# A change to a kernel

A Trainium2 kernel in Tile for eight cores. Each change is traced through the code before it is run; then its result is given, and at the end why.

## The inputs

From the reference program:

~~~python
D_MODEL = 1024
BATCH = 1
SEQ = 2048
DEPTH = 1
HEAD_DIM = 64
D_MIX = D_MODEL
D_RWKV = D_MIX // 2
D_FOX = D_MIX - D_RWKV
H_RWKV = D_RWKV // HEAD_DIM
H_FOX = D_FOX // HEAD_DIM
DECAY_LORA = 64
AAA_LORA = 64
Q_BLOCK = 128
NORM_EPS = 1e-6
GN_EPS = 64e-5
RW_COLS = 3 * D_RWKV + DECAY_LORA + AAA_LORA
FOX_COLS = 3 * D_FOX + H_FOX
GATE_COLS = D_MIX
D_IN_PROJ = RW_COLS + FOX_COLS + GATE_COLS
kernel_name = "hymba_rwkv7_fox_hybrid"
_first_inputs = setup_float32
_narrow_inputs = setup_float32
~~~

The reference program's inputs, by name, type and shape, before any split over the cores:

~~~text
x: bfloat16 [1, 2048, 1024]
norm_g: bfloat16 [1, 1024]
w_in: bfloat16 [1, 1024, 4232]
rw_mu: bfloat16 [1, 1664]
rw_w_up: bfloat16 [1, 64, 512]
rw_w0: bfloat16 [1, 512]
rw_a_up: bfloat16 [1, 64, 512]
rw_a0: bfloat16 [1, 512]
rw_k_k: bfloat16 [1, 512]
rw_k_a: bfloat16 [1, 512]
rw_r_k: bfloat16 [1, 8, 64]
rw_gn_g: bfloat16 [1, 512]
rw_gn_b: bfloat16 [1, 512]
fox_q_g: bfloat16 [1, 64]
fox_k_g: bfloat16 [1, 64]
fox_b_f: bfloat16 [1, 8]
w_out: bfloat16 [1, 1024, 1024]
final_g: bfloat16 [1024]
~~~

## The kernel

This version passes the check below.

~~~python
import math
from itertools import zip_longest
import numpy as np
import ml_dtypes
import concourse.bass as bass
import concourse.tile as tile
from concourse import mybir
F32 = mybir.dt.float32
BF = mybir.dt.bfloat16
ACT = mybir.ActivationFunctionType
ALU = mybir.AluOpType
AX = mybir.AxisListType
GROUPS = [list(range(8))]
NEG = -1.0e30
def input_shard_spec():
    every = ("core_a", "core_b", "hbm")
    spec = {nm: (None, every) for nm in ("rw_w0", "rw_a0", "rw_k_k", "rw_k_a", "rw_gn_g", "rw_gn_b")}
    spec["rw_r_k"] = (None, every, None)
    spec["rw_w_up"] = (None, None, every)
    spec["rw_a_up"] = (None, None, every)
    return spec
def _constants():
    i = np.arange(128)
    eye = np.eye(128)
    same = (i[:, None] // 64) == (i[None, :] // 64)
    s = (i % 64)[:, None]
    t = np.arange(64)[None, :]
    cols = {}
    cols["ident"] = eye
    cols["ones"] = same * 1.0
    cols["mq"] = np.where(i[None, :] > i[:, None], NEG, 0.0)
    cols["mk"] = np.where(i[None, :] < i[:, None], NEG, 0.0)
    cols["swap"] = np.roll(eye, 64, axis=1)
    cols["center"] = eye - same / 64.0
    strict = (s < t) * 1.0
    incl = (s <= t) * 1.0
    cols["m4"] = np.concatenate([strict, incl, strict, incl], 1)
    cols["eye2"] = (t == s) * 1.0
    def level(row, col, l):
        return ((row >> (l + 1)) == (col >> (l + 1))) & (((row >> l) & 1) == 1) & (((col >> l) & 1) == 0)
    cols["l0"] = level(s, t, 0) * 1.0
    for l in range(6):
        cols["lt%d" % l] = level(t, s, l) * 1.0
    where, at, parts = {}, 0, []
    for k, v in cols.items():
        where[k] = (at, v.shape[1])
        at += v.shape[1]
        parts.append(v)
    return np.concatenate(parts, 1).astype(np.float32), where
def kernel(tc, ins, outs):
    nc = tc.nc
    out = outs[0]
    x = ins["x"]
    w_in = ins["w_in"]
    const_np, where = _constants()
    ncol = const_np.shape[1]
    ctab = nc.inline_tensor(const_np.astype(ml_dtypes.bfloat16), name="ctab")
    ftab_np = np.zeros((128, 144), np.float32)
    ftab_np[0:8, 0:8] = np.triu(np.ones((8, 8)), 1)
    ftab_np[0:8, 8:16] = 1.0
    i128 = np.arange(128)
    ftab_np[:, 16:144] = (i128[:, None] % 64) == (i128[None, :] % 64)
    ftab = nc.inline_tensor(ftab_np, name="ftab")
    WARM = 12
    mtab_np = np.ones((8, 4), np.float32)
    mtab_np[0, 0] = 0.0
    mtab = nc.inline_tensor(mtab_np, name="mtab")
    from contextlib import ExitStack
    with ExitStack() as es:
        cp = es.enter_context(tc.sbuf_pool(name="cp", bufs=1))
        wk = es.enter_context(tc.sbuf_pool(name="wk", bufs=2))
        pa = es.enter_context(tc.psum_pool(name="pa", bufs=4))
        psc = es.enter_context(tc.psum_pool(name="psc", bufs=3))
        po = es.enter_context(tc.psum_pool(name="po", bufs=1))
        hpb = es.enter_context(tc.sbuf_pool(name="hpb", bufs=1))
        mid = tc.sbuf_pool(name="mid", bufs=1)
        mp_ = mid.__enter__()
        def T2(name):
            return mp_.tile([128, 1024], BF, name=name)
        early = tc.sbuf_pool(name="early", bufs=1)
        ep_ = early.__enter__()
        def PA(shape=(128, 512), dt=F32):
            return pa.tile(list(shape), dt, name="pa_t", tag="pa")
        def SC(shape=(128, 512), dt=F32):
            return psc.tile(list(shape), dt, name="ps_t", tag="ps")
        pid = nc.partition_id()
        E_ = mybir.EngineType
        man0 = tc.manual_schedule(engines={E_.PE, E_.Activation, E_.DVE, E_.Pool, E_.SP})
        man0.__enter__()
        hp = [hpb.tile([128, 8, 8, 128], BF, name="hp%d" % b, tag="hp%d" % b) for b in range(2)]
        hl = hpb.tile([128, 8, 2, 2, 64], BF, name="hl", tag="hl")
        f_all = cp.tile([8, 256], F32, name="f_all")
        cm0 = tc.collective(replica_groups=GROUPS, shared_outs=[h[:] for h in hp] + [hl[:], f_all[:]], sems=4)
        cc = cm0.__enter__()
        idn = cp.tile([128, 256], BF, name="idn")
        consts = cp.tile([128, ncol - 256], BF, name="consts")
        def C(k):
            a, n = where[k]
            return idn[:, a:a + n] if a < 256 else consts[:, a - 256:a - 256 + n]
        xa = ep_.tile([128, 2, 1024], BF, name="xa")
        xe = ep_.tile([4, 1024], BF, name="xe")
        def load_x(eng, j, q):
            eng.dma_start(out=xa[q * 64:q * 64 + 64, j, :], in_=x[0, bass.ds(pid * 64 + (j * 2 + q) * 512, 64), :])
        def load_xe(eng, b):
            eng.dma_start(out=xe[b:b + 1, :], in_=x[0, bass.ds(pid * 64 + (b * 512 - 1) if b else (pid * 64 + 511) & 511, 1), :])
        ngr = cp.tile([8, 128], BF, name="ngr")
        rows = cp.tile([12, 64], BF, name="rows")
        wl = ep_.tile([128, 8, 136], BF, name="wl")
        wv = w_in[0].rearrange("(k p) c -> p k c", p=128)
        wt = cp.tile([128, 8, 512], BF, name="wt")
        xm = cp.tile([4, 1], F32, name="xm")
        bfv = cp.tile([8, 1], BF, name="bfv")
        nc.scalar.preload_act_table_set("exp_and_others")
        nc.scalar.dma_start(out=idn[:], in_=ctab[:, 0:256])
        nc.sync.dma_start(out=ngr[:], in_=ins["norm_g"][0, :].rearrange("(k p) -> k p", p=128))
        load_x(nc.sync, 0, 0)
        load_x(nc.scalar, 0, 1)
        nc.sync.dma_start(out=wl[:, :, 0:128], in_=wv[:, :, 1536:1664])
        load_x(nc.scalar, 1, 0)
        load_x(nc.sync, 1, 1)
        nc.scalar.dma_start(out=wl[:, :, 128:136], in_=wv[:, :, 3200:3208])
        load_xe(nc.gpsimd, 0)
        load_xe(nc.gpsimd, 1)
        load_xe(nc.gpsimd, 2)
        load_xe(nc.gpsimd, 3)
        nc.sync.dma_start(out=rows[3:5, :], in_=ins["rw_mu"][0, 1536:1664].rearrange("(i c) -> i c", i=2))
        nc.sync.dma_start(out=rows[0:3, :], in_=ins["rw_mu"][0, 0:1536].rearrange("(i c) -> i c", i=3)[:, bass.ds(pid * 64, 64)])
        nc.sync.dma_start(out=xm[:], in_=mtab[bass.ds(pid, 1), :].rearrange("o (p c) -> (o p) c", c=1))
        for n, nm in enumerate(("rw_k_k", "rw_k_a", "rw_r_k", "rw_w0", "rw_a0", "fox_q_g", "fox_k_g")):
            src = ins[nm][0, :, :] if nm == "rw_r_k" else ins[nm][0:1, :]
            (nc.sync if n % 2 else nc.gpsimd).dma_start(out=rows[5 + n:6 + n, :], in_=src)
        offs = [0, 512, 1024, 2688, 3208, 3720, 1664, 2176]
        def load_w(eng, s):
            eng.dma_start(out=wt[:, :, s * 64:s * 64 + 64], in_=wv[:, :, bass.ds(pid * 64 + offs[s], 64)])
        wup = cp.tile([128, 64], BF, name="wup")
        load_w(nc.sync, 1)
        load_w(nc.sync, 0)
        load_w(nc.sync, 2)
        nc.sync.dma_start(out=wup[0:64, :], in_=ins["rw_w_up"][0])
        nc.sync.dma_start(out=wup[64:128, :], in_=ins["rw_a_up"][0])
        nc.sync.dma_start(out=bfv[:], in_=ins["fox_b_f"][0, :].rearrange("(p o) -> p o", o=1))
        ft = cp.tile([128, 144], F32, name="ft")
        gnr = cp.tile([128, 2, 64], BF, name="gnr")
        eps6 = cp.tile([128, 5], F32, name="eps6")
        for i, v in enumerate((1e-6, 64e-5, -0.5, 10.0 * math.log(2.0), 1e-30)):
            nc.vector.memset(eps6[:, i:i + 1], v)
        qa = cp.tile([128, 2048], BF, name="qa")
        ka = cp.tile([128, 2048], BF, name="ka")
        nc.vector.memset(qa[64:128, :], 0.0)
        nc.vector.memset(ka[64:128, :], 0.0)
        nc.vector.memset(qa[64:67, :], 1.0)
        raw, mix = {}, {}
        for nm in ("r", "k", "v"):
            raw[nm] = mp_.tile([128, 2, 514], BF, name="raw_" + nm)
            nc.vector.memset(raw[nm][0:64, 0, 1:2], 0.0)
            mix[nm] = cp.tile([128, 1024], BF, name="mix_" + nm)
        vfs = cp.tile([128, 1024], BF, name="vfs")
        thw = mp_.tile([128, 16, 66], F32, name="thw")
        nc.vector.memset(thw[:, :, 0:2], 0.0)
        rst = mp_.tile([128, 8, 66], BF, name="rst")
        nc.vector.memset(rst[:], 1.0)
        nc.vector.memset(rst[:, :, 0:2], 0.0)
        tha = T2("tha")
        cs = mp_.tile([128, 16, 66], F32, name="cs")
        ep = mp_.tile([128, 16, 66], BF, name="ep")
        em = mp_.tile([128, 16, 64], BF, name="em")
        ar = cp.tile([128, 2, 16, 64], BF, name="ar")
        nb = cp.tile([128, 16, 64], BF, name="nb")
        kt = cp.tile([128, 16, 64], BF, name="kt")
        rp = cp.tile([128, 16, 64], BF, name="rp")
        ect = cp.tile([128, 16], F32, name="ect")
        kp = cp.tile([128, 1024], BF, name="kp")
        rh = cp.tile([128, 16, 2, 64], BF, name="rh")
        nbt = cp.tile([128, 16, 64], BF, name="nbt")
        ktt = cp.tile([128, 16, 64], BF, name="ktt")
        vt = cp.tile([128, 16, 64], BF, name="vt")
        va = cp.tile([128, 16, 65], BF, name="va")
        nc.vector.memset(va[:, :, 64:65], 2.0)
        am = cp.tile([128, 16, 4, 64], BF, name="am")
        wu = cp.tile([128, 16, 2, 64], BF, name="wu")
        rpr = cp.tile([128, 16, 64], BF, name="rpr")
        qq = cp.tile([128, 16, 64], BF, name="qq")
        one8 = mp_.tile([8, 4, 64], F32, name="one8")
        nc.vector.memset(one8[:], 1.0)
        nc.vector.memset(one8[:, :, 0:1], 0.0)
        cex = cp.tile([8, 8], F32, name="cex")
        nc.vector.memset(cex[:], 0.0)
        zt = cp.tile([128, 128], BF, name="zt")
        nc.vector.memset(zt[:], 0.0)
        pv = PA((128, 8), BF)
        nc.tensor.transpose(pv[:], ngr[:], C("ident")[0:8, 0:8])
        ng = cp.tile([128, 8], F32, name="ng")
        nc.vector.tensor_copy(ng[:], pv[:])
        ss = cp.tile([128, 3], F32, name="ss")
        rs = cp.tile([128, 3], F32, name="rs")
        rt = cp.tile([128, 3], F32, name="rt")
        own = [ep_.tile([128, 8, 128], BF, name="own%d" % b) for b in range(2)]
        own_l = ep_.tile([128, 2, 2, 64], BF, name="own_l")
        f_own = ep_.tile([8, 2, 2, 64], F32, name="f_own")
        bf32 = cp.tile([8, 1], F32, name="bf32")
        vec = cp.tile([128, 9], F32, name="vec")
        omu = cp.tile([128, 4], F32, name="omu")
        V = lambda i: vec[:, i:i + 1]
        he = ep_.tile([128, 8, 4], BF, name="he")
        pes = ep_.tile([128, 4], F32, name="pes")
        def norm_sq(n, src, i):
            sq = wk.tile([128, 1024], BF, name="sq", tag="sq", bufs=1)
            nc.scalar.activation(sq[0:n], src, ACT.Square, accum_out=ss[0:n, i:i + 1])
        def norm_rs(n, i):
            nc.vector.tensor_scalar(rt[0:n, i:i + 1], ss[0:n, i:i + 1], 1.0 / 1024, 1e-6, ALU.mult, ALU.add)
            nc.gpsimd.tensor_tensor(rs[0:n, i:i + 1], rt[0:n, i:i + 1], eps6[0:n, 2:3], ALU.pow)
        def own_scale(j):
            nc.vector.tensor_scalar_mul(xa[:, j, :], xa[:, j, :], rs[:, j:j + 1])
        def own_tr(j, k0):
            pt = PA((128, 4, 128), BF)
            for k in range(4):
                nc.tensor.transpose(pt[:, k, :], xa[:, j, (k0 + k) * 128:(k0 + k + 1) * 128], C("ident"))
            nc.vector.tensor_tensor(own[j][:, k0:k0 + 4, :], pt[:], ng[:, k0:k0 + 4].unsqueeze(2).to_broadcast([128, 4, 128]), ALU.mult)
        low_done = []
        def own_low(j):
            pl = PA((128, 2, 64))
            for k in range(8):
                nc.tensor.matmul(pl[:], wl[:, k, 0:128], own[j][:, k, :], start=(k == 0), stop=(k == 7))
            lm = wk.tile([128, 2, 64], F32, name="lm", tag="lm")
            nc.scalar.activation(lm[:], pl[:], ACT.Copy, scale=omu[:, 3:4])
            nc.vector.scalar_tensor_tensor(lm[:, :, 1:64], pl[:, :, 0:63], V(3), lm[:, :, 1:64], ALU.mult, ALU.add)
            nc.vector.scalar_tensor_tensor(lm[:, :, 0], pes[:, 2 * j:2 * j + 2], V(3), lm[:, :, 0], ALU.mult, ALU.add)
            nc.scalar.activation(own_l[0:64, j], lm[0:64], ACT.Tanh)
            low_done.append(nc.vector.tensor_copy(own_l[64:128, j], lm[64:128]))
        def own_f(j):
            pf = PA((8, 128))
            for k in range(8):
                nc.tensor.matmul(pf[:], wl[:, k, 128:136], own[j][:, k, :], start=(k == 0), stop=(k == 7))
            nc.vector.tensor_scalar_add(f_own[:, j], pf[:].rearrange("p (q t) -> p q t", q=2), bf32[:])
        norm_sq(128, xa[:, 0, :], 0)
        norm_sq(128, xa[:, 1, :], 1)
        norm_sq(4, xe[:], 2)
        norm_rs(128, 0)
        own_scale(0)
        own_tr(0, 0)
        norm_rs(128, 1)
        own_tr(0, 4)
        own_scale(1)
        norm_rs(4, 2)
        nc.vector.tensor_mul(rs[0:4, 2:3], rs[0:4, 2:3], xm[:])
        nc.vector.tensor_scalar_mul(xe[:], xe[:], rs[0:4, 2:3])
        pv = PA((128, 12))
        for h in range(2):
            nc.tensor.matmul(pv[h * 64:h * 64 + 64, :], rows[0:12, :], C("ident")[0:12, 0:12], start=True, stop=True)
        nc.vector.tensor_copy(vec[0:64, 3:4], pv[0:64, 3:4])
        nc.vector.tensor_copy(vec[64:128, 3:4], pv[64:128, 4:5])
        nc.vector.tensor_copy(vec[:, 0:3], pv[:, 0:3])
        nc.vector.tensor_copy(vec[:, 4:9], pv[:, 5:10])
        nc.vector.tensor_scalar(omu[:], vec[:, 0:4], -1.0, 1.0, ALU.mult, ALU.add)
        own_tr(1, 0)
        own_tr(1, 4)
        pt = PA((128, 8, 4), BF)
        for k in range(8):
            nc.tensor.transpose(pt[:, k, :], xe[:, k * 128:(k + 1) * 128], C("ident")[0:4, 0:4])
        nc.vector.tensor_tensor(he[:], pt[:], ng[:].unsqueeze(2).to_broadcast([128, 8, 4]), ALU.mult)
        ple = PA((128, 4))
        for k in range(8):
            nc.tensor.matmul(ple[:], wl[:, k, 0:128], he[:, k, :], start=(k == 0), stop=(k == 7))
        nc.vector.tensor_copy(pes[:], ple[:])
        own_low(0)
        own_low(1)
        gate_t = cp.tile([1, 64], BF, name="gate_t")
        nc.sync.dma_start(out=gate_t[:], in_=own_l[0:1, 1, 1, :])
        nc.sync.dma_start(out=consts[:], in_=ctab[:, 256:])
        nc.vector.tensor_copy(bf32[:], bfv[:])
        own_f(0)
        own_f(1)
        load_w(nc.sync, 6)
        load_w(nc.sync, 7)
        load_w(nc.sync, 3)
        load_w(nc.sync, 4)
        load_w(nc.sync, 5)
        nc.sync.dma_start(out=ft[:], in_=ftab[:])
        nc.sync.dma_start(out=gnr[:, 0, :], in_=ins["rw_gn_g"][0, :].partition_broadcast(128))
        nc.sync.dma_start(out=gnr[:, 1, :], in_=ins["rw_gn_b"][0, :].partition_broadcast(128))
        pt_ = cp.tile([128, 16, 2, 64], BF, name="pt_")
        H = cp.tile([128, 32, 64], BF, name="H")
        def send(b):
            return cc.remote_dma_broadcast_einops(
                hp[b][:].rearrange("p r k t -> p r (k t)"), own[b][:].rearrange("p k t -> p (k t)"),
                remote_sem=cc.sems[b], repeat="R p c -> S p R c")
        send(0)
        nc.gpsimd.memset(pt_[:], 0.0)
        nc.gpsimd.memset(H[:], 0.0)
        nc.gpsimd.memset(ka[64:70, :], 1.0)
        cc.remote_dma_broadcast_einops(
            hl[:].rearrange("p r j q t -> p r (j q t)"), own_l[:].rearrange("p j q t -> p (j q t)"),
            remote_sem=cc.sems[2], repeat="R p c -> S p R c")
        send(1)
        inc = cc.remote_dma_broadcast_einops(f_all[:], f_own[:].rearrange("p j q t -> p (j q t)"), remote_sem=cc.sems[3], rearrange="R S c -> S R c")
        cc.wait_inc(cc.sems[0], 16, acquire=[hp[0][:]])
        cc.wait_inc(cc.sems[2], 16, acquire=[hl[:]])
        cc.wait_inc(cc.sems[3], inc, acquire=[f_all[:]])
        cc.wait_inc(cc.sems[1], 16, acquire=[hp[1][:]])
        cm0.__exit__(None, None, None)
        hv = cp.tile([128, 9], F32, name="hv")
        nc.vector.tensor_scalar_mul(hv[:], vec[:], 0.5)
        oka = cp.tile([128, 1], F32, name="oka")
        nc.vector.tensor_scalar(oka[:], V(5), -0.5, 1.0, ALU.mult, ALU.add)
        gq = cp.tile([128, 1], F32, name="gq")
        nc.vector.tensor_copy(gq[64:128], pv[64:128, 11:12])
        nc.vector.tensor_scalar_mul(gq[0:64], pv[0:64, 10:11], 0.125)
        lam = 0.5 * math.exp(-0.5)
        def proj2(s, j):
            p = PA()
            for k in range(8):
                for h in range(2):
                    nc.tensor.matmul(p[h * 64:h * 64 + 64, :], wt[:, k, s * 64:s * 64 + 64], hp[j][:, :, k, h * 64:h * 64 + 64], start=(k == 0), stop=(k == 7))
            return p
        qk = {}
        def projqk(b):
            p = SC()
            q = b % 2
            for k in range(8):
                nc.tensor.matmul(p[:], wt[:, k, 384:512], hp[b // 2][:, :, k, q * 64:q * 64 + 64], start=(k == 0), stop=(k == 7))
            s2 = wk.tile([128, 512], BF, name="s2", tag="b2")
            nc.scalar.activation(s2[:], p[:], ACT.Square)
            qk[b] = p, s2
        def qknorm(b):
            p, s2 = qk[b]
            pn = PA()
            nc.tensor.matmul(pn[:], C("ones"), s2[:], start=True, stop=True)
            ms = wk.tile([128, 512], F32, name="ms", tag="f4", bufs=4)
            nc.scalar.activation(ms[:], pn[:], ACT.Ln, scale=1.0 / 64, bias=eps6[:, 0:1])
            rn = wk.tile([128, 512], F32, name="rn", tag="f4", bufs=4)
            nc.scalar.activation(rn[:], ms[:], ACT.Exp, scale=-0.5)
            bs = slice(b * 512, (b + 1) * 512)
            nc.vector.scalar_tensor_tensor(qa[0:64, bs], p[0:64, :], gq[0:64], rn[0:64, :], ALU.mult, ALU.mult)
            nc.vector.scalar_tensor_tensor(ka[0:64, bs], p[64:128, :], gq[64:128], rn[64:128, :], ALU.mult, ALU.mult)
        def projraw(nm, s, j):
            p = proj2(s, j)
            rw_ = raw[nm]
            nc.scalar.copy(rw_[:, j, 2:514], p[:])
        def mixd(nm, s, j):
            rw_ = raw[nm]
            ms_ = mix[nm][:, j * 512:(j + 1) * 512]
            nc.vector.tensor_scalar_mul(ms_, rw_[:, j, 2:514], omu[:, s:s + 1])
            nc.vector.tensor_copy(rw_[64:128, j, 1:2], rw_[0:64, j, 513:514])
            if j:
                nc.vector.tensor_copy(rw_[0:64, 1, 1:2], rw_[64:128, 0, 513:514])
            nc.vector.scalar_tensor_tensor(ms_, rw_[:, j, 1:513], V(s), ms_, ALU.mult, ALU.add)
        def projv(j):
            p = proj2(3, j)
            nc.scalar.copy(vfs[:, j * 512:(j + 1) * 512], p[:])
        thbs = {}
        def wa(b):
            pw = PA()
            for h in range(2):
                nc.tensor.matmul(pw[h * 64:h * 64 + 64, :], wup[0:64, :], hl[0:64, :, b, h, :], start=True, stop=True)
            thb = wk.tile([128, 512], F32, name="thb", tag="f4", bufs=4)
            nc.scalar.activation(thb[:], pw[:], ACT.Tanh, scale=0.5, bias=hv[:, 7:8])
            thbs[b] = thb
            pw2 = PA()
            for h in range(2):
                nc.tensor.matmul(pw2[h * 64:h * 64 + 64, :], wup[64:128, :], hl[64:128, :, b, h, :], start=True, stop=True)
            nc.scalar.activation(tha[:, b * 512:(b + 1) * 512], pw2[:], ACT.Tanh, scale=0.5, bias=hv[:, 8:9])
        def wa_d(b):
            js = slice(b * 8, b * 8 + 8)
            nc.vector.tensor_scalar_add(thw[:, js, 2:66], thbs[b][:].rearrange("p (c t) -> p c t", t=64), 1.0)
            nc.vector.tensor_tensor_scan(
                cs[:, js].rearrange("p c t -> p (c t)"), rst[:].rearrange("p c t -> p (c t)"), thw[:, js].rearrange("p c t -> p (c t)"), 0.0, ALU.mult, ALU.add)
        def decays(j):
            js = slice(j * 8, j * 8 + 8)
            nc.scalar.activation(ep[:, js], cs[:, js], ACT.Exp, scale=-lam)
            nc.scalar.activation(em[:, js], cs[:, js, 2:66], ACT.Exp, scale=lam)
        HT = lambda name: wk.tile([128, 512], BF, name=name, tag=name, bufs=1)
        half_ = {}
        c3 = lambda a: a.rearrange("p (c t) -> p c t", t=64)
        def kkprep(j):
            kkr = HT("kkr")
            k2 = HT("k2")
            nc.vector.tensor_scalar_mul(kkr[:], mix["k"][:, j * 512:(j + 1) * 512], V(4))
            nc.vector.tensor_mul(k2[:], kkr[:], kkr[:])
            half_[j] = kkr, k2
        def kkprep2(j):
            kf = HT("kf")
            nc.vector.tensor_scalar(kf[:], tha[:, j * 512:(j + 1) * 512], hv[:, 5:6], oka[:], ALU.mult, ALU.add)
            nc.vector.tensor_mul(kp[:, j * 512:(j + 1) * 512], mix["k"][:, j * 512:(j + 1) * 512], kf[:])
        kkn = {}
        def kknorm(j):
            kkr, k2 = half_[j]
            pn = PA()
            nc.tensor.matmul(pn[:], C("ones"), k2[:], start=True, stop=True)
            km = wk.tile([128, 512], F32, name="km", tag="f4", bufs=4)
            nc.scalar.activation(km[:], pn[:], ACT.Ln, scale=float(2 ** 20), bias=eps6[:, 4:5])
            kn = wk.tile([128, 512], F32, name="kn", tag="f4", bufs=4)
            nc.scalar.activation(kn[:], km[:], ACT.Exp, scale=-0.5, bias=eps6[:, 3:4])
            kkn[j] = kn
        def kknorm_b(j):
            kkr, k2 = half_[j]
            kn = kkn[j]
            na = HT("na")
            nc.vector.tensor_scalar(na[:], tha[:, j * 512:(j + 1) * 512], -0.5, -0.5, ALU.mult, ALU.add)
            kk = HT("kk")
            nc.vector.scalar_tensor_tensor(kk[:], kn[:], 1e12, kkr[:], ALU.min, ALU.mult)
            js = slice(j * 8, j * 8 + 8)
            bs = slice(j * 512, (j + 1) * 512)
            nc.vector.tensor_mul(ar[:, 0, js], c3(kk[:]), ep[:, js, 1:65])
            nb0 = HT("nb0")
            nc.vector.tensor_mul(nb0[:], kk[:], na[:])
            nc.vector.tensor_mul(nb[:, js], c3(nb0[:]), em[:, js])
            nc.vector.tensor_mul(ar[:, 1, js], c3(mix["r"][:, bs]), ep[:, js, 2:66])
            nc.vector.tensor_mul(kt[:, js], c3(kp[:, bs]), em[:, js])
            for h in range(2):
                T0 = j * 8 + h * 4
                for par in range(2):
                    nc.gpsimd.tensor_copy(rp[par * 64:par * 64 + 64, T0:T0 + 4, :], ar[h * 64:h * 64 + 64, 1, j * 8 + par:j * 8 + 8:2, :])
                    q = 1 - par
                    nc.gpsimd.tensor_copy(ect[q * 64:q * 64 + 64, T0:T0 + 4], ep[h * 64:h * 64 + 64, j * 8 + par:j * 8 + 8:2, 65])
        half = lambda d: d.rearrange("p (h m) c -> p m h c", h=2)
        def tok(j, src, dst, eng):
            p = PA((128, 4, 128), BF)
            for m in range(4):
                nc.tensor.transpose(p[:, m, :], src(j * 4 + m), C("ident"))
            eng(half(dst[:, j * 8:j * 8 + 8]), p[:].rearrange("p m (h c) -> p m h c", h=2))
        flat = lambda a: (lambda m: a[:, 2 * m:2 * m + 2, :].rearrange("p c t -> p (c t)"))
        plain = lambda a: (lambda m: a[:, m * 128:(m + 1) * 128])
        def tok_vt(j):
            p = PA((128, 4, 128))
            for m in range(4):
                nc.tensor.matmul(p[:, m, :], plain(mix["v"])(j * 4 + m), C("center"), start=True, stop=True)
            nc.scalar.copy(half(vt[:, j * 8:j * 8 + 8]), p[:].rearrange("p m (h c) -> p m h c", h=2))
        def tok_va(j):
            tok(j, plain(vfs), va[:, :, 0:64], nc.scalar.copy)
        def tok_rh(j):
            tok(j, flat(ar[:, 0]), rh[:, :, 0, :], nc.scalar.copy)
        def tok_nb(j):
            tok(j, flat(nb), nbt[:], nc.scalar.copy)
        def tok_kt(j):
            tok(j, flat(kt), ktt[:], nc.scalar.copy)
        fa = mp_.tile([8, 256], F32, name="fa")
        dd = fa[:].rearrange("p (b t) -> p b t", b=4)
        fb = mp_.tile([8, 256], F32, name="fb")
        fc = mp_.tile([8, 4, 64], F32, name="fc")
        dp = mp_.tile([8, 3, 256], BF, name="dp")
        off = cp.tile([8, 4], F32, name="off")
        lastdma = []
        def fgate_a():
            nc.scalar.activation(fa[:], f_all[:], ACT.Abs)
            nc.scalar.activation(fa[:], fa[:], ACT.Exp, scale=-1.0)
            nc.scalar.activation(fa[:], fa[:], ACT.Ln, bias=1.0)
            nc.gpsimd.tensor_scalar_min(fb[:], f_all[:], 0.0)
            nc.gpsimd.tensor_sub(fb[:], fa[:], fb[:])
            nc.vector.tensor_tensor_scan(fc[:].rearrange("p b t -> p (b t)"), one8[:].rearrange("p b t -> p (b t)"), fb[:], 0.0, ALU.mult, ALU.add)
            nc.vector.tensor_copy(cex[:, 4:8], fc[:, :, 63])
            for b in range(3):
                nc.vector.tensor_add(cex[:, b + 1:b + 2], cex[:, b:b + 1], cex[:, 4 + b:5 + b])
        def fgate_b():
            pc = PA((8, 4))
            nc.tensor.matmul(pc[:], ft[0:8, 0:8], cex[:, 4:8], start=True, stop=False)
            nc.tensor.matmul(pc[:], ft[0:8, 8:16], cex[:, 0:4], start=False, stop=True)
            nc.vector.tensor_copy(off[:], pc[:])
            nc.gpsimd.tensor_add(dd, fc[:], off[:].unsqueeze(2).to_broadcast([8, 4, 64]))
            ddf = fa[:]
            for i in range(3):
                nc.gpsimd.tensor_copy(dp[:, i, :], ddf)
                if i < 2:
                    nc.gpsimd.tensor_sub(ddf, ddf, dp[:, i, :])
            for i in range(3):
                for b in range(4):
                    lastdma.append(nc.sync.dma_start(
                        out=ka[64 + i:65 + i, b * 512:(b + 1) * 512].rearrange("o (r t) -> o r t", t=64),
                        in_=dp[:, i, b * 64:(b + 1) * 64]))
        def chunks(T):
            j, h, m = T // 8, (T % 8) // 4, T % 4
            for par in range(2):
                yield par, j * 8 + 2 * m + par, slice(h * 64, h * 64 + 64), slice(par * 64, par * 64 + 64)
        m4 = C("m4").rearrange("p (g t) -> p g t", t=64)
        b8 = lambda k: C(k).unsqueeze(1).to_broadcast([128, 8, 64])
        def group(g):
            gs = slice(g * 8, g * 8 + 8)
            for n, T0 in enumerate(range(g * 8, g * 8 + 8, 2)):
                p = PA((128, 2, 4, 64))
                for i in range(2):
                    for par, c, hsl, psl in chunks(T0 + i):
                        nc.tensor.matmul(p[psl, i, 0:2, :], nb[hsl, c, :], ar[hsl, :, c, :], start=True, stop=True)
                        nc.tensor.matmul(p[psl, i, 2:4, :], kt[hsl, c, :], ar[hsl, :, c, :], start=True, stop=True)
                m44 = m4.unsqueeze(1).to_broadcast([128, 2, 4, 64])
                if n % 2:
                    at = wk.tile([128, 2, 4, 64], BF, name="at", tag="at", bufs=1)
                    nc.scalar.copy(at[:], p[:])
                    nc.vector.tensor_tensor(am[:, T0:T0 + 2], at[:], m44, ALU.mult)
                else:
                    nc.vector.tensor_tensor(am[:, T0:T0 + 2], p[:], m44, ALU.mult)
                yield
            A = wk.tile([128, 8, 64], BF, name="A", tag="tm")
            for i0 in (0, 4):
                p = PA((128, 4, 64))
                for i in range(4):
                    for par, c, hsl, psl in chunks(g * 8 + i0 + i):
                        nc.tensor.matmul(p[psl, i, :], ar[hsl, 0, c, :], nb[hsl, c, :], start=True, stop=True)
                nc.vector.tensor_tensor(A[:, i0:i0 + 4], p[:], C("l0").unsqueeze(1).to_broadcast([128, 4, 64]), ALU.mult)
            X = wk.tile([128, 8, 64], BF, name="X", tag="X", bufs=4)
            XT = wk.tile([128, 8, 64], BF, name="XT", tag="XT", bufs=4)
            nc.vector.tensor_tensor(X[:], A[:], b8("eye2"), ALU.add)
            cts = {}
            for l in range(1, 6):
                ct = wk.tile([128, 8, 64], BF, name="ct%d" % l, tag="ct%d" % l, bufs=2)
                eng = nc.vector if l < 3 else nc.gpsimd
                eng.tensor_tensor(ct[:], am[:, gs, 0, :], b8("lt%d" % l), ALU.mult)
                cts[l] = ct
                if l == 1:
                    tm = wk.tile([128, 8, 64], BF, name="tm", tag="tm")
                    nc.vector.tensor_tensor(tm[:], am[:, gs, 0, :], b8("lt0"), ALU.mult)
                    nc.vector.tensor_tensor(XT[:], tm[:], b8("eye2"), ALU.add)
            yield
            p = PA((128, 8, 64))
            for i in range(8):
                T = g * 8 + i
                for par, c, hsl, psl in chunks(T):
                    nc.tensor.matmul(p[psl, i, :], am[psl, T, 2, :], vt[psl, T, :], start=True, stop=True)
            nc.scalar.copy(rh[:, gs, 1, :], p[:])
            for l in range(1, 6):
                yield
                ct = cts[l]
                pz = PA((128, 8, 64))
                for i in range(8):
                    for par, c, hsl, psl in chunks(g * 8 + i):
                        nc.tensor.matmul(pz[psl, i, :], ct[psl, i, :], X[psl, i, :], start=True, stop=True)
                Z = wk.tile([128, 8, 64], BF, name="Z", tag="Z")
                nc.scalar.copy(Z[:], pz[:])
                yield
                p2 = PA((128, 8, 64))
                for i in range(8):
                    for par, c, hsl, psl in chunks(g * 8 + i):
                        nc.tensor.matmul(p2[psl, i, :], Z[psl, i, :], XT[psl, i, :], start=True, stop=True)
                if l < 5:
                    p1 = PA((128, 8, 64))
                    for psl in (slice(0, 64), slice(64, 128)):
                        nc.tensor.matmul(p1[psl], C("eye2")[psl], X[psl], start=True, stop=False)
                    for i in range(8):
                        for par, c, hsl, psl in chunks(g * 8 + i):
                            nc.tensor.matmul(p1[psl, i, :], XT[psl, i, :], Z[psl, i, :], start=False, stop=(i == 7))
                    Xn = wk.tile([128, 8, 64], BF, name="Xn", tag="X", bufs=4)
                    nc.scalar.copy(Xn[:], p1[:])
                    X = Xn
                XTn = wk.tile([128, 8, 64], BF, name="XTn", tag="XT", bufs=4)
                nc.vector.tensor_tensor(XTn[:], p2[:], XT[:], ALU.add)
                XT = XTn
            yield
            for i0 in range(0, 8, 4):
                p = PA((128, 4, 2, 64))
                for i in range(4):
                    T = g * 8 + i0 + i
                    for par, c, hsl, psl in chunks(T):
                        nc.tensor.matmul(p[psl, i, :, :], XT[psl, i0 + i, :], rh[psl, T, :, :], start=True, stop=True)
                nc.scalar.copy(wu[:, g * 8 + i0:g * 8 + i0 + 4], p[:])
            yield
            p = PA((128, 8, 64))
            for i in range(8):
                T = g * 8 + i
                for par, c, hsl, psl in chunks(T):
                    nc.tensor.matmul(p[psl, i, :], wu[psl, T, 0, :], nbt[psl, T, :], start=True, stop=True)
            for par in range(2):
                psl = slice(par * 64, par * 64 + 64)
                nc.vector.tensor_tensor(pt_[psl, gs, 1 - par, :], p[psl], C("eye2")[psl].unsqueeze(1).to_broadcast([64, 8, 64]), ALU.add)
            p = PA((128, 8, 64))
            for i in range(8):
                T = g * 8 + i
                for par, c, hsl, psl in chunks(T):
                    nc.tensor.matmul(p[psl, i, :], nbt[psl, T, :], wu[psl, T, 1, :], start=True, stop=False)
                    nc.tensor.matmul(p[psl, i, :], ktt[psl, T, :], vt[psl, T, :], start=False, stop=True)
            nc.scalar.copy(qq[:, gs], p[:])
            p = PA((128, 8, 64))
            for i in range(8):
                T = g * 8 + i
                for par, c, hsl, psl in chunks(T):
                    nc.tensor.matmul(p[psl, i, :], wu[psl, T, 0, :], am[psl, T, 1, :], start=True, stop=True)
            nc.vector.tensor_tensor(rpr[:, gs], p[:], rp[:, gs], ALU.add)
        man0.__exit__(None, None, None)
        man = tc.manual_schedule(engines={E_.PE, E_.Activation, E_.DVE})
        man.__enter__()
        warm = PA()
        for i in range(WARM):
            nc.tensor.matmul(warm[:], C("ident"), own[1][:, 0:4, :], start=True, stop=True)
        G0, G1_ = group(0), group(1)
        def go(gen, n=1):
            for _ in range(n):
                next(gen, None)
        projraw("k", 1, 0)
        mixd("k", 1, 0)
        kkprep(0)
        wa(0)
        wa_d(0)
        wa(1)
        projraw("r", 0, 0)
        nc.scalar.preload_act_table_set("natural_log_exp_and_others")
        kknorm(0)
        mixd("r", 0, 0)
        kkprep2(0)
        decays(0)
        kknorm_b(0)
        projraw("v", 2, 0)
        projraw("k", 1, 1)
        go(G0, 5)
        mixd("v", 2, 0)
        tok_vt(0)
        wa_d(1)
        decays(1)
        projraw("r", 0, 1)
        mixd("k", 1, 1)
        kkprep(1)
        go(G0, 2)
        kkprep2(1)
        kknorm(1)
        mixd("r", 0, 1)
        go(G0)
        kknorm_b(1)
        go(G0)
        projqk(0)
        go(G0)
        tok_rh(0)
        go(G0)
        go(G1_)
        go(G0)
        projraw("v", 2, 1)
        go(G1_)
        go(G0)
        go(G1_)
        fgate_a()
        nc.vector.tensor_scalar_mul(gnr[:], gnr[:], 0.5)
        go(G0)
        go(G1_)
        tok_nb(0)
        go(G0)
        go(G1_)
        qknorm(0)
        go(G0)
        mixd("v", 2, 1)
        tok_kt(0)
        tok_vt(1)
        go(G0)
        go(G1_)
        projqk(1)
        go(G0)
        go(G1_)
        fgate_b()
        go(G1_)
        qknorm(1)
        go(G1_)
        projqk(2)
        go(G1_)
        qknorm(2)
        go(G1_)
        projqk(3)
        go(G1_)
        qknorm(3)
        nc.scalar.preload_act_table_set("exp_and_others")
        man.__exit__(None, None, None)
        early.__exit__(None, None, None)
        mid.__exit__(None, None, None)
        lp = es.enter_context(tc.sbuf_pool(name="late", bufs=1, reuse_waits="tile"))
        yt = lp.tile([128, 16, 128], BF, name="yt")
        sgt = lp.tile([128, 16, 128], BF, name="sgt")
        G1 = lp.tile([128, 16, 64], BF, name="G1")
        B1 = lp.tile([128, 16, 64], BF, name="B1")
        bon = lp.tile([128, 16], F32, name="bon")
        rkp = lp.tile([128, 1024], BF, name="rkp")
        vb = lp.tile([128, 16, 64], BF, name="vb")
        gp = [lp.tile([128, 4, 128], BF, name="gp%d" % i) for i in range(2)]
        for g_ in gp:
            nc.gpsimd.memset(g_[:], 0.0)
            nc.gpsimd.memset(g_[:, :, 0:3], 1.0)
        man = tc.manual_schedule(engines={mybir.EngineType.PE})
        man.__enter__()
        def chain():
            for cg in range(31):
                T, par = cg // 2, cg % 2
                q = 1 - par
                qsl = slice(q * 64, q * 64 + 64)
                p = PA((128, 64))
                nc.tensor.matmul(p[:], C("swap"), qq[:, T, :], start=True, stop=(cg == 0))
                if cg:
                    nc.tensor.matmul(p[:], pt_[:, T, :, :], H[:, cg, :], start=False, stop=True)
                nc.scalar.activation(H[qsl, cg + 1, :], p[qsl, :], ACT.Copy, scale=ect[qsl, T:T + 1])
                yield
        def bonus():
            nc.gpsimd.tensor_mul(rkp[:], mix["r"][:], kp[:])
            nc.gpsimd.tensor_scalar(rkp[:], rkp[:], V(6), None, ALU.mult)
            p = SC((128, 8, 128), BF)
            for m in range(8):
                nc.tensor.transpose(p[:, m, :], mix["v"][:, m * 128:(m + 1) * 128], C("ident"))
            for j in range(2):
                nc.scalar.copy(half(vb[:, j * 8:j * 8 + 8]), p[:, j * 4:j * 4 + 4].rearrange("p m (h c) -> p m h c", h=2))
            pb = SC((128, 8, 2))
            for m in range(8):
                nc.tensor.matmul(pb[:, m, :], rkp[:, m * 128:(m + 1) * 128], C("ones")[:, 0:128:64], start=True, stop=True)
            nc.vector.tensor_scalar_mul(
                bon[:].rearrange("p (j h m) -> p j m h", j=2, h=2), pb[:].rearrange("p (j m) h -> p j m h", j=2), 0.5)
        def gates(b):
            p = PA((128, 4, 128))
            q, j = b % 2, b // 2
            for i in range(4):
                if i:
                    yield
                for k in range(8):
                    for e in range(2):
                        nc.tensor.matmul(p[e * 64:e * 64 + 64, i, :], hp[j][:, 2 * i + e, k, q * 64:q * 64 + 64], wt[:, k, 256:384], start=(k == 0), stop=(k == 7))
            th = wk.tile([128, 4, 128], F32, name="th", tag="f4", bufs=4)
            nc.scalar.activation(th[:], p[:], ACT.Tanh, scale=0.5)
            bs = slice(b * 4, b * 4 + 4)
            nc.vector.scalar_tensor_tensor(sgt[:, bs, :], th[:], 1.0, p[:], ALU.add, ALU.mult)
            nc.gpsimd.tensor_tensor(G1[:, bs], sgt[:, bs, 0:64], gnr[:, 0, :].unsqueeze(1).to_broadcast([128, 4, 64]), ALU.mult)
            t1 = wk.tile([128, 4, 64], F32, name="tb", tag="tb", bufs=1)
            nc.gpsimd.tensor_tensor(t1[:], vb[:, bs], bon[:, bs].unsqueeze(2).to_broadcast([128, 4, 64]), ALU.mult)
            nc.gpsimd.tensor_tensor(t1[:], t1[:], gnr[:, 1, :].unsqueeze(1).to_broadcast([128, 4, 64]), ALU.add)
            nc.gpsimd.tensor_tensor(B1[:, bs], t1[:], sgt[:, bs, 0:64], ALU.mult)
        def fox_max(G):
            mp = wk.tile([128, 4, 4], F32, name="mp", tag="mp")
            if G < 3:
                nc.vector.memset(mp[:], NEG)
            for i4 in range(4):
                i = G * 4 + i4
                for kb in range(G + 1):
                    n = 512 if kb < G else (i4 + 1) * 128
                    p = psc.tile([128, 512], F32, name="ps_t", tag="ps")
                    nc.tensor.matmul(p[:, :n], qa[:, i * 128:(i + 1) * 128], ka[:, kb * 512:kb * 512 + n], start=True, stop=(kb < G))
                    if kb == G:
                        nc.tensor.matmul(p[:, n - 128:n], C("ident"), C("mq"), start=False, stop=True)
                    nc.vector.reduce_max(mp[:, i4, kb:kb + 1], p[:, :n], AX.X)
                    yield
            gm = wk.tile([128, 4], F32, name="gm", tag="gm")
            nc.vector.tensor_reduce(gm[:], mp[:], AX.X, ALU.max, negate=True)
            g_ = gp[G % 2]
            for i in range(3):
                nc.vector.tensor_copy(g_[:, :, 3 + i], gm[:])
                if i < 2:
                    nc.vector.tensor_sub(gm[:], gm[:], g_[:, :, 3 + i])
            yield
            p = psc.tile([128, 512], F32, name="pg_t", tag="ps")
            for i4 in range(4):
                nc.tensor.matmul(p[:, i4 * 128:(i4 + 1) * 128], g_[:, i4, :], C("ident"), start=True, stop=True)
            nc.vector.tensor_copy(qa[64:70, G * 512:(G + 1) * 512], p[0:6, :])
        def fox_out(G):
            acc = po.tile([128, 4, 65], F32, name="po_t", tag="po")
            nj = 4 * G + 4
            nc.tensor.matmul(acc[:], zt[:], va[:, 0:4, :], start=True, stop=False)
            es_ = {}
            LAG = 2
            for j in range(nj + LAG):
                if j < nj:
                    q0 = max(0, j - 4 * G) * 128
                    p = PA() if G else SC()
                    diag = j >= 4 * G
                    nc.tensor.matmul(p[:, q0:512], ka[:, j * 128:(j + 1) * 128], qa[:, G * 512 + q0:(G + 1) * 512], start=True, stop=not diag)
                    if diag:
                        nc.tensor.matmul(p[:, q0:q0 + 128], C("ident"), C("mk"), start=False, stop=True)
                    e = wk.tile([128, 512], BF, name="e", tag="e", bufs=4)
                    nc.scalar.activation(e[:, q0:512], p[:, q0:512], ACT.Exp)
                    es_[j] = e
                jj = j - LAG
                if jj >= 0:
                    e = es_.pop(jj)
                    for i4 in range(max(0, jj - 4 * G), 4):
                        nc.tensor.matmul(acc[:, i4, :], e[:, i4 * 128:(i4 + 1) * 128], va[:, jj, :], start=False, stop=(jj == nj - 1 and i4 == 3))
                if j < nj + LAG - 1:
                    yield
            rl = wk.tile([128, 4, 1], F32, name="rl", tag="rl")
            nc.vector.reciprocal(rl[:], acc[:, :, 64:65])
            gs = slice(G * 4, G * 4 + 4)
            if G == 3:
                for i in range(4):
                    nc.vector.scalar_tensor_tensor(yt[:, 12 + i, 64:128], acc[:, i, 0:64], rl[:, i], sgt[:, 12 + i, 64:128], ALU.mult, ALU.mult)
                return
            ob = lp.tile([128, 4, 64], BF, name="ob%d" % G)
            obs[G] = ob
            nc.vector.tensor_tensor(ob[:], acc[:, :, 0:64], rl[:].to_broadcast([128, 4, 64]), ALU.mult)
        obs = {}
        def fox_gate(G):
            gs = slice(G * 4, G * 4 + 4)
            nc.vector.tensor_tensor(yt[:, gs, 64:128], obs[G][:], sgt[:, gs, 64:128], ALU.mult)
        def rw_out(b):
            bs = slice(b * 4, b * 4 + 4)
            p = PA((128, 4, 64))
            for i in range(4):
                T = b * 4 + i
                for par in range(2):
                    psl = slice(par * 64, par * 64 + 64)
                    o = p[psl, i, :]
                    nc.tensor.matmul(o, am[psl, T, 3, :], vt[psl, T, :], start=True, stop=False)
                    nc.tensor.matmul(o, am[psl, T, 1, :], wu[psl, T, 1, :], start=False, stop=False)
                    nc.tensor.matmul(o, rpr[psl, T, :], H[psl, 2 * T + par, :], start=False, stop=True)
            y2 = wk.tile([128, 4, 64], F32, name="y2", tag="y2")
            nc.scalar.activation(y2[:], p[:], ACT.Square)
            vr = wk.tile([128, 4, 1], F32, name="vr", tag="vr")
            nc.vector.tensor_reduce(vr[:, :, 0], y2[:], AX.X, ALU.add)
            nc.vector.tensor_scalar(vr[:], vr[:], 1.0 / 64, 64e-5, ALU.mult, ALU.add)
            nc.gpsimd.tensor_tensor(vr[:], vr[:], eps6[:, 2:3].unsqueeze(1).to_broadcast([128, 4, 1]), ALU.pow)
            yn = wk.tile([128, 4, 64], BF, name="yn", tag="yn")
            nc.vector.tensor_tensor(yn[:], p[:], vr[:].to_broadcast([128, 4, 64]), ALU.mult)
            nc.vector.tensor_tensor(yn[:], yn[:], G1[:, bs], ALU.mult)
            nc.vector.tensor_tensor(yt[:, bs, 0:64], yn[:], B1[:, bs], ALU.add)
        wo = lp.tile([128, 8, 1024], BF, name="wo")
        xr = lp.tile([128, 4, 512], BF, name="xr")
        fg = lp.tile([128, 512], BF, name="fg")
        with tc.issue_after(lastdma[-1].ins):
            nc.sync.dma_start(out=wo[0:64], in_=ins["w_out"][0, 0:512, :].rearrange("(r p) d -> p r d", p=64))
            nc.sync.dma_start(out=wo[64:128], in_=ins["w_out"][0, 512:1024, :].rearrange("(r p) d -> p r d", p=64))
            for d in range(2):
                ds = slice(d * 64, d * 64 + 64)
                nc.sync.dma_start(out=xr[ds], in_=x[0].rearrange("(b n) c -> n b c", b=4)[bass.ds(pid * 64, 64), :, d * 512:(d + 1) * 512])
                nc.sync.dma_start(out=fg[ds, :], in_=ins["final_g"][d * 512:(d + 1) * 512].partition_broadcast(64))
        og = {}
        ya_all = hpb.tile([128, 4, 8, 64], BF, name="ya_all", tag="hl")
        yas = [ya_all[:, b] for b in range(4)]
        tcc = []
        def tailA(b):
            p = PA((128, 4, 128), BF)
            for i in range(4):
                nc.tensor.transpose(p[:, i, :], yt[:, b * 4 + i, :], C("ident"))
            yo = wk.tile([128, 8, 64], BF, name="yo", tag="yo")
            nc.vector.tensor_copy(yo[:].rearrange("p s t -> p (s t)"), p[:].rearrange("p i t -> p (i t)"))
            cc = tcc[0]
            inc = cc.remote_dma_broadcast_einops(yas[b], yo[:], remote_sem=cc.sems[b], rearrange="R p S t -> S p R t")
            cc.wait_inc(cc.sems[b], inc, acquire=[yas[b]])
        def tailB(b):
            ya = yas[b]
            p = PA()
            nc.tensor.matmul(p[:], C("ident"), xr[:, b, :], start=True, stop=False)
            for r in range(8):
                for d in range(2):
                    nc.tensor.matmul(p[d * 64:d * 64 + 64, :], ya[:, r, :], wo[:, r, d * 512:(d + 1) * 512], start=False, stop=(r == 7))
            sq = wk.tile([128, 1024], BF, name="sq", tag="sq", bufs=1)
            fs = wk.tile([128, 1], F32, name="fs", tag="fs")
            nc.scalar.activation(sq[:, 0:512], p[:], ACT.Square, accum_out=fs[:])
            tst[b] = (p, fs)
        tst = {}
        def tailC(b):
            res, fs = tst[b]
            pf = PA((128, 1))
            nc.tensor.matmul(pf[:], ft[:, 16:144], fs[:], start=True, stop=True)
            fr = wk.tile([128, 1], F32, name="fr", tag="fr")
            nc.vector.tensor_scalar(fr[:], pf[:], 1.0 / 1024, 1e-6, ALU.mult, ALU.add)
            nc.gpsimd.tensor_tensor(fr[:], fr[:], eps6[:, 2:3], ALU.pow)
            oo = wk.tile([128, 512], BF, name="oo", tag="b2")
            o = og[b]
            cc = tcc[0]
            nh = 2 if b == 3 else 1
            w = 512 // nh
            for h in range(nh):
                hs = slice(h * w, h * w + w)
                nc.vector.scalar_tensor_tensor(oo[:, hs], res[:, hs], fr[:], fg[:, hs], ALU.mult, ALU.mult)
                inc = cc.remote_dma_broadcast_einops(o[h], oo[:, hs], remote_sem=cc.sems[4 + b + h], repeat="R p c -> S p R c")
            for h in range(nh):
                cc.wait_inc(cc.sems[4 + b + h], inc, acquire=[o[h]])
                for d in range(2):
                    (nc.sync if d else nc.scalar).dma_start(
                        out=out[0, b * 512:(b + 1) * 512, d * 512 + h * w:d * 512 + (h + 1) * w].rearrange("(r t) c -> t r c", r=8),
                        in_=o[h][d * 64:d * 64 + 64])
        def open_tail():
            for h in range(2):
                t = hpb.tile([128, 8, 8, 128], BF, name="og%d" % h, tag="hp%d" % h)
                v = t[:].rearrange("p r k t -> p (r k t)")
                for e in range(2):
                    b = 2 * h + e
                    n = 2 if b == 3 else 1
                    og[b] = [v[:, e * 4096 + i * (4096 // n):e * 4096 + (i + 1) * (4096 // n)].rearrange("p (r c) -> p r c", r=8) for i in range(n)]
            cm = tc.collective(replica_groups=GROUPS, shared_outs=[ya_all[:]] + [o for b in range(4) for o in og[b]], sems=9)
            tcc.append(es.enter_context(cm))
        def run(gen):
            for _ in gen:
                pass
        def steps(gen, n):
            for _ in range(n):
                next(gen, None)
        ch, m0, o0, m1, m2, o1 = chain(), fox_max(0), fox_out(0), fox_max(1), fox_max(2), fox_out(1)
        gt = [gates(b) for b in range(4)]
        units = [lambda: tok_rh(1), lambda: steps(m0, 2), lambda: projv(0), lambda: bonus(), lambda: steps(m0, 3), lambda: run(gt[0]), lambda: tok_nb(1), lambda: run(m0), lambda: tok_kt(1),
                 lambda: run(gt[1]), lambda: tok_va(0), lambda: steps(m1, 2), lambda: steps(o0, 2), lambda: steps(m1, 2), lambda: steps(o0, 2), lambda: steps(m1, 2), lambda: run(o0),
                 lambda: steps(m1, 2)]
        for n, u in enumerate(units):
            if n % 2 == 0 or n > 9:
                next(G1_, None)
            steps(ch, 1)
            u()
        run(G1_)
        steps(m1, 1)
        steps(ch, 1)
        projv(1)
        steps(ch, 1)
        run(gt[2])
        run(m1)
        steps(ch, 1)
        tok_va(1)
        steps(m2, 1)
        for i in range(14):
            steps(ch, 1)
            if i < 12:
                steps(m2, 1)
            if i >= 2:
                steps(o1, 1)
        run(ch)
        run(o1)
        run(gt[3])
        run(m2)
        m3, o2, o3 = fox_max(3), fox_out(2), fox_out(3)
        def dummies(n):
            wz = PA()
            for i in range(n):
                nc.tensor.matmul(wz[:], C("ident"), wo[:, 0, 0:512], start=True, stop=True)
        def pairs(n):
            for i in range(n):
                steps(m3, 1)
                steps(o2, 1)
        steps(m3, 2)
        rw_out(0)
        pairs(3)
        rw_out(1)
        pairs(2)
        fox_gate(0)
        fox_gate(1)
        open_tail()
        pairs(1)
        rw_out(2)
        pairs(1)
        tailA(0)
        pairs(2)
        tailA(1)
        pairs(2)
        tailB(0)
        steps(m3, 2)
        steps(o2, 1)
        steps(m3, 1)
        steps(o2, 1)
        steps(m3, 1)
        run(o2)
        tailB(1)
        fox_gate(2)
        tailC(0)
        run(m3)
        rw_out(3)
        steps(o3, 4)
        tailA(2)
        steps(o3, 2)
        tailC(1)
        steps(o3, 4)
        tailB(2)
        steps(o3, 5)
        tailC(2)
        run(o3)
        dummies(4)
        tailA(3)
        dummies(9)
        tailB(3)
        tailC(3)
        man.__exit__(None, None, None)
~~~

## The check

Each version is built for the chip and then run in the instruction-level simulator with its race detector on. The run must end, and the outputs must be finite and agree with the reference within bounds. A version can fail by a data race, a semaphore race, a deadlock, NaN or inf, wrong values, a read of memory that it has not written, or a refusal by the build. The simulator fills memory that was never written with NaN and refuses most reads of bytes that still belong to an earlier tile. Tile gives a tile its slot at its first write; tiles of one tag take their slots in the order in which the code first writes them, while other ready work may be reordered; a deadlock over slots is found when the kernel is built.

## Change 1, to the kernel above

~~~diff
--- before.py
+++ after.py
@@ -508,15 +508,15 @@
                     tm = wk.tile([128, 8, 64], BF, name="tm", tag="tm")
                     nc.vector.tensor_tensor(tm[:], am[:, gs, 0, :], b8("lt0"), ALU.mult)
                     nc.vector.tensor_tensor(XT[:], tm[:], b8("eye2"), ALU.add)
-            yield
-            p = PA((128, 8, 64))
-            for i in range(8):
-                T = g * 8 + i
-                for par, c, hsl, psl in chunks(T):
-                    nc.tensor.matmul(p[psl, i, :], am[psl, T, 2, :], vt[psl, T, :], start=True, stop=True)
-            nc.scalar.copy(rh[:, gs, 1, :], p[:])
             for l in range(1, 6):
                 yield
+                if l == 4:
+                    p = PA((128, 8, 64))
+                    for i in range(8):
+                        T = g * 8 + i
+                        for par, c, hsl, psl in chunks(T):
+                            nc.tensor.matmul(p[psl, i, :], am[psl, T, 2, :], vt[psl, T, :], start=True, stop=True)
+                    nc.scalar.copy(rh[:, gs, 1, :], p[:])
                 ct = cts[l]
                 pz = PA((128, 8, 64))
                 for i in range(8):
@@ -598,27 +598,27 @@
         projraw("v", 2, 0)
         projraw("k", 1, 1)
         go(G0, 5)
-        mixd("v", 2, 0)
-        tok_vt(0)
+        projraw("r", 0, 1)
         wa_d(1)
         decays(1)
-        projraw("r", 0, 1)
         mixd("k", 1, 1)
         kkprep(1)
-        go(G0, 2)
-        kkprep2(1)
+        go(G0)
+        projqk(0)
         kknorm(1)
         mixd("r", 0, 1)
-        go(G0)
+        kkprep2(1)
+        go(G0)
+        mixd("v", 2, 0)
         kknorm_b(1)
         go(G0)
-        projqk(0)
-        go(G0)
+        tok_vt(0)
         tok_rh(0)
         go(G0)
-        go(G1_)
-        go(G0)
         projraw("v", 2, 1)
+        go(G0)
+        go(G1_)
+        go(G0)
         go(G1_)
         go(G0)
         go(G1_)
@@ -627,12 +627,12 @@
         go(G0)
         go(G1_)
         tok_nb(0)
+        tok_kt(0)
         go(G0)
         go(G1_)
         qknorm(0)
         go(G0)
         mixd("v", 2, 1)
-        tok_kt(0)
         tok_vt(1)
         go(G0)
         go(G1_)
@@ -870,7 +870,7 @@
                 next(gen, None)
         ch, m0, o0, m1, m2, o1 = chain(), fox_max(0), fox_out(0), fox_max(1), fox_max(2), fox_out(1)
         gt = [gates(b) for b in range(4)]
-        units = [lambda: tok_rh(1), lambda: steps(m0, 2), lambda: projv(0), lambda: bonus(), lambda: steps(m0, 3), lambda: run(gt[0]), lambda: tok_nb(1), lambda: run(m0), lambda: tok_kt(1),
+        units = [lambda: tok_rh(1), lambda: tok_nb(1), lambda: tok_kt(1), lambda: steps(m0, 2), lambda: projv(0), lambda: bonus(), lambda: steps(m0, 3), lambda: run(gt[0]), lambda: run(m0),
                  lambda: run(gt[1]), lambda: tok_va(0), lambda: steps(m1, 2), lambda: steps(o0, 2), lambda: steps(m1, 2), lambda: steps(o0, 2), lambda: steps(m1, 2), lambda: run(o0),
                  lambda: steps(m1, 2)]
         for n, u in enumerate(units):
~~~

### Trace

1. The diff, hunk by hunk.
 - `group`: the block that fills `rh[:, gs, 1, :]` from `am[..., 2, :]` and `vt` moves from before the level loop to the top of `l == 4`. One `yield` disappears. One `pa` bank is involved.
 - First phase: `projraw("r", 0, 1)`, `projqk(0)`, `kkprep2(1)`, `mixd("v", 2, 0)`, `tok_vt(0)`, `projraw("v", 2, 1)` and several `go(...)` calls change place. Tags touched are `pa`, `ps`, `f4`, `b2`, `kf`, `X`, `XT` and `Z`.
 - `tok_kt(0)` moves to directly after `tok_nb(0)`. It writes `ktt` and uses one `pa` bank.
 - `units`: `tok_nb(1)` and `tok_kt(1)` move to places 1 and 2. `projv`, `bonus`, the `m0` steps and `gt[0]` move later.

2. Generator steps are counted first. Old `group`: 1-4 are the `am` pairs, 5 is A/X/ct, 6 is the rh block (stopping at the l=1 yield), 7-16 are five pairs, 17 is `wu`, 18 is the final block. New: step 5 runs into the loop and stops at the l=1 yield. Step 6 is pz of l=1, 7 its p2, 8/9 are l=2, 10/11 are l=3, 12 is the rh block plus pz of l=4, 13 is p2 of l=4, 14/15 are l=5, 16 is `wu`, 17 the final block. So there are 17 steps.

3. New first phase for G0. `go(G0, 5)` gives 5. Then: 6 after `kkprep(1)`, 7 after `kkprep2(1)`, 8 after `kknorm_b(1)`, 9 after `tok_rh(0)`, 10 after `projraw("v", 2, 1)`. 11 and 12 alternate with G1 steps 1, 2 and 3. 13 follows `fgate_a`, 14 follows `tok_nb(0)`/`tok_kt(0)`, 15 follows `qknorm(0)`, 16 follows `tok_vt(1)`, 17 follows `projqk(1)`. G0 finishes exactly, with no step left out. G1 takes 1, 2, 3, 4, 5 (before `qknorm(0)`), 6, 7, then 8 to 12, ending the phase at 12.

4. Does G0's moved rh block read `vt` after its write? It sits at step 12. `tok_vt(0)`, between steps 8 and 9, writes `half(vt[:, j * 8:j * 8 + 8])` for T 0-7. Before it, `mixd("v", 2, 0)` fills `mix["v"][:, 0:512]`, after `projraw("v", 2, 0)`. `am[..., 2, :]` is complete at step 4. At step 16 `rh[psl, T, :, :]` needs both halves: half 0 from `tok_rh(0)` before step 9, half 1 from step 12. Every write precedes its read.

5. G1's rh block is at step 12, in the last `go(G1_)` before `qknorm(3)`. `tok_vt(1)` runs before G0's step 16, well earlier, and needs `mixd("v", 2, 1)` directly above it, which needs `projraw("v", 2, 1)`. That closes it for T 8-15.

6. G0's step 17 reads `nbt` and `ktt` for T 0-7; `tok_nb(0)` and `tok_kt(0)` stand before step 14, and their sources `nb` and `kt` come from `kknorm_b(0)`. `rp` and `ect` are Pool copies from that same call, whose dependency Tile records.

7. Is the half-1 preparation still in dependency order?
 - `wa_d(1)` reads `thbs[1]`, made by `wa(1)`; `decays(1)` follows it.
 - `mixd("k", 1, 1)` follows `projraw("k", 1, 1)`; its boundary column comes from `rw_[64:128, 0, 513:514]`, written by the half-0 projection.
 - `kknorm(1)` reads k2 from `kkprep(1)`. `mixd("r", 0, 1)` follows `projraw("r", 0, 1)`.
 - `kkprep2(1)` reads `tha` from `wa(1)` and `mix["k"]`, writing `kp` half 1.
 - `kknorm_b(1)` comes after all of these, so `kn`, `kkr`, `tha`, `ep`, `em`, `mix["r"]` and `kp` exist.

8. Could tags wait in a cycle, given that PE, Activation and DVE are held to code order? `f4` (4 slots): thb0, thb1, km0, kn0, then km1. thb0 is released by `wa_d(0)` and thb1 by `wa_d(1)`, which the new order still places before `kknorm(1)`, so km1 and kn1 find slots. By ms of `qknorm(0)`, km0 and kn0 are long dead. The `bufs=1` tags `kkr`, `k2` and `kf` are rewritten only after `kknorm_b(0)` and `kkprep2(0)` have read them.

9. `XT` (4 slots) in first-write order: a0, a1, a2, a3, a4, b0, a5, b1, b2, b3, and so on. a4 can take a0's slot, read last in step 7. b0 can take a1's, read last at step 9. a5 can take a2's, read at 11; b1 a3's, read at 13; b2 a4's, read at 15. b3 can take a5's, read at G0's step 16; b4 b0's, read at G1's step 7. All readers come earlier in code. `X` runs a0-a4 then b0-b4, with at most two live in a group. `Z` (2 slots) is written and read one step later; G1's first Z at step 6 comes after G0's last was consumed at 15.

10. `ps` (3 slots): `projqk(0)` now holds one bank from after G0 step 6 until `qknorm(0)`. No other `SC()` in this phase comes between, since `projqk(1)` follows `qknorm(0)`. `b2` holds s2 of block 0 over the same span with a second slot free. Its weights, `wt[:, k, 384:512]`, are loaded by `load_w(nc.sync, 6)` and `7`, issued earlier.

11. `pa` (4 slots): step 12 now opens `p` and then `pz`, each emptied by the next Activation copy in code order (`rh`, then `Z`). Step 13 opens p2 and p1, read by DVE and Activation. No `pa` tile is held across a yield in `group`. Each bank reuse waits on a reader earlier in the code, so no cycle forms. A PE write meeting a reader of the same bank is a hazard that the Trainium skill's PSUM page warns raises a collision; here the copies depend on the matmuls and the next writer waits for the slot's release.

12. Accumulation bits: the moved block uses only `start=True, stop=True` matmuls into separate columns, and gets its own bank. The p1 group, with its wide `start=True` seed and later adds, keeps its separate tile; nothing moves inside it. No accumulating group loses its bits.

13. At the phase boundary G1's Z of l=4 stays live. It is a `wk` tile, so `early.__exit__` and `mid.__exit__` do not free it. `XT`, `X` and `cts` are also in `wk`. The late reads `ar`, `nb`, `kt`, `mix` and `vfs` are in `cp`.

14. Second phase: 18 units as before. G1 advances at n = 0, 2, 4, 6, 8: steps 13, 14, 15, 16, 17. `tok_rh(1)` at n=0 precedes `wu` at n=6. The final block at n=8 runs before that unit, and needs `nbt`/`ktt` for T 8-15: `tok_nb(1)` is n=1 and `tok_kt(1)` is n=2. Had the old `tok_kt(1)` place, n=8, been kept, the final block would have read too early; the reordered list closes this. Further advances at n > 9 find an ended generator and `next(..., None)` absorbs them.

15. The chain at n=16 reaches cg=16, T=8, and reads `qq[:, 8, :]` and `pt_`, written at n=8. `bonus` at n=5 precedes `run(gt[0])` at n=7, so `vb` and `bon` exist. `projv(0)` at n=4 precedes `tok_va(0)` at n=10, and `o0` starts at n=12, after `run(m0)` at n=8 has written `qa[64:70, 0:512]`.

16. Does `ps` tangle with `bonus` between `m0` steps? Each `fox_max` bank is read in the step that opens it, by its own `reduce_max` or, for the last one, by the `tensor_copy` into `qa`, and both `bonus` banks have readers in that call. No holding bank remains.

17. Semaphores, shapes, collective calls and table sets are unaltered; `projqk(0)` adds no function, only an earlier Square. The riskiest new access is G1's final read of `ktt`, closed by `tok_kt(1)` at n=2. No fault was found, so a pass is forecast.

Verdict before the run: it passes the check (chance of passing: 94 in 100).

### Result

The version passed the check.

## Why change 1 passed

A near version read memory that it had not written, or went out of bounds:

~~~text
concourse.bass_interp.WorkerFailure: Worker process crashed during simulation: 1 (exit code 1), 2 (exit code 1), 3 (exit code 1), 4 (exit code 1), 5 (exit code 1), 6 (exit code 1), 7 (exit code 1), 8 (exit code 1)
Worker 1 raised RuntimeError: Attempt to read data for sbuf tensor ktt_214 (id: 47) accessed memory that's uninitialized
(The other workers' errors are in this exception's `raised`, and on stderr.)
~~~

From that version to this one:

~~~diff
--- before.py
+++ after.py
@@ -628,4 +628,5 @@
         go(G1_)
         tok_nb(0)
+        tok_kt(0)
         go(G0)
         go(G1_)
@@ -633,5 +634,4 @@
         go(G0)
         mixd("v", 2, 1)
-        tok_kt(0)
         tok_vt(1)
         go(G0)
@@ -871,5 +871,5 @@
         ch, m0, o0, m1, m2, o1 = chain(), fox_max(0), fox_out(0), fox_max(1), fox_max(2), fox_out(1)
         gt = [gates(b) for b in range(4)]
-        units = [lambda: tok_rh(1), lambda: steps(m0, 2), lambda: projv(0), lambda: bonus(), lambda: steps(m0, 3), lambda: run(gt[0]), lambda: tok_nb(1), lambda: run(m0), lambda: tok_kt(1),
+        units = [lambda: tok_rh(1), lambda: tok_nb(1), lambda: tok_kt(1), lambda: steps(m0, 2), lambda: projv(0), lambda: bonus(), lambda: steps(m0, 3), lambda: run(gt[0]), lambda: run(m0),
                  lambda: run(gt[1]), lambda: tok_va(0), lambda: steps(m1, 2), lambda: steps(o0, 2), lambda: steps(m1, 2), lambda: steps(o0, 2), lambda: steps(m1, 2), lambda: run(o0),
                  lambda: steps(m1, 2)]
~~~

The easiest break is the last step of `group` for the second group. Moving the rh block into `l == 4` removes one `yield`, so a group takes 17 advances where it took 18.

`G1_` has made 12 when the first phase ends. In the `units` loop, `if n % 2 == 0 or n > 9:` advances it at n = 0, 2, 4, 6 and 8, so advance 17 comes at n = 8, before that iteration's `u()`. It runs `nc.tensor.matmul(p[psl, i, :], ktt[psl, T, :], vt[psl, T, :], start=False, stop=True)` for T 8 to 15.

In the near version's list `lambda: tok_kt(1)` is unit 8, so this read is written ahead of the copy that fills that half of `ktt`. Its message says that `ktt_214` "accessed memory that's uninitialized". It gives no tile index, but in that version `tok_kt(0)` still stands before G0's advances 16 and 17 and fills T 0 to 7, so the unwritten half is T 8 to 15. In the passing list `tok_nb(1)` is unit 1 and `tok_kt(1)` unit 2, so both halves are written first. In the kernel before the change the eighteenth advance came at n = 10, after unit 8.

The rule comes from the code and the message: Tile orders a read after writes already traced, and a write that comes later in the code cannot supply it.

The trace in hindsight. Step 14 decided it: it counted G1 advances 13 to 17 at n = 0, 2, 4, 6, 8, and said of the old list that "the final block would have read too early". The near version's run agrees. One clause of step 8 is wrong: neither `kknorm_b(0)` nor `kkprep2(0)` reads `k2`; its reader is the matmul in `kknorm(0)`, which stands before both, so the order it claims still holds. Recounted: 18 advances before and 17 after; G1 at 12 when the phase ends; `wu` at n = 6 after `tok_rh(1)` at n = 0; chain trip cg = 16 at n = 16, after `qq` at n = 8. The pass settles that the tags of steps 8 to 11 give no slot deadlock in the build, and, for the simulator, the read order of steps 4 to 7. Step 11's bank collision on a chip is not run.

To carry over. When an edit removes a `yield` from a generator advanced at fixed places, recount its advances to the last one, and check that every tile its later blocks read is written, in code order, before the advance that now reaches them.
